# A change to a kernel

A Trainium2 kernel in raw Bass. Each change is traced through the code before it is run; then its result is given, and at the end why.

## The inputs

From the reference program:

~~~python
D_MODEL = 1024
BATCH = 1
SEQ = 512
DEPTH = 2
N_META = 16
BLOCK = 128
PAD = BLOCK - N_META
MLA_HEADS = 8
MLA_NOPE = 64
MLA_ROPE = 32
MLA_QK = MLA_NOPE + MLA_ROPE
MLA_V = 64
Q_LORA = 384
KV_LORA = 256
ROPE_BASE = 10000.0
FOX_HEADS = 8
FOX_DIM = 64
CONV_WIDTH = 3
D_FF = 4 * D_MODEL
EPS = 1e-6
NEG = -1e30
N_EVEN = (DEPTH + 1) // 2
N_ODD = DEPTH // 2
ATTN_SPLITS = (Q_LORA, KV_LORA, MLA_ROPE, FOX_HEADS * FOX_DIM, FOX_HEADS * FOX_DIM, FOX_HEADS * FOX_DIM, FOX_HEADS)
ATTN_IN = Q_LORA + KV_LORA + MLA_ROPE + 3 * FOX_HEADS * FOX_DIM + FOX_HEADS
MIX_OUT = MLA_HEADS * MLA_V + FOX_HEADS * FOX_DIM
DEPTH_2 = 1
D_MIX = D_MODEL
GDN_HEADS = 4
GDN_DK = 128
GDN_DV = 128
GDN_CHUNK = 64
CONV_K = 4
A_LOG_MIN = 1.0
A_LOG_MAX = 8.0
DIFF_HEADS = 4
DIFF_D = 64
ROPE_THETA = 10000.0
Q_BLOCK = 128
LAMBDA_STD = 0.1
SUBLN_EPS = 1e-5
GDN_QK = GDN_HEADS * GDN_DK
GDN_V = GDN_HEADS * GDN_DV
DIFF_QK = DIFF_HEADS * 2 * DIFF_D
DIFF_V = DIFF_HEADS * 2 * DIFF_D
def setup_inputs(seed=0):
    out = dict(first_inputs(seed))
    for name, value in second_inputs(seed + 1).items():
        if name != "x":
            out[name + "_2"] = value
    return out
def setup_inputs(seed=0):
    import zlib
    import numpy as np
    out = dict(_drawn_inputs(seed))
    spreads = {}
    factors = {'g_mix': 3.453,
     'g_mlp': 3.128,
     'g_cq': 8.0,
     'g_ckv': 8.0,
     'g_q_mla': 8.0,
     'g_k_mla': 8.0,
     'g_q_fox': 8.0,
     'g_k_fox': 8.0,
     'b_forget': 64.0,
     'w_norm_2': 4.822,
     'dt_bias_2': 8.0,
     'gdn_norm_w_2': 150.584,
     'q_norm_w_2': 8.0,
     'k_norm_w_2': 8.0,
     'lambda_q1_2': 8.0,
     'lambda_k1_2': 200.0,
     'lambda_q2_2': 3.367,
     'lambda_k2_2': 3.013,
     'subln_w_2': 194.619}
    for name, (base, spread) in spreads.items():
        noise = np.random.default_rng([zlib.crc32(name.encode()), seed]).standard_normal(out[name].shape)
        drawn = base * np.exp(spread * noise) if base else spread * noise
        out[name] = __import__('jax').numpy.asarray(drawn.astype(out[name].dtype))
    for name, factor in factors.items():
        out[name] = (out[name] * factor).astype(out[name].dtype)
    return out
~~~

## The kernel

This version passes the check below. Parts that the changes do not touch are left out, as marked.

~~~python
from contextlib import ExitStack
import numpy as np
import concourse.bass as bass
import concourse.mybir as mybir
F32 = mybir.dt.float32
F32R = mybir.dt.float32r
BF16 = mybir.dt.bfloat16
ALU = mybir.AluOpType
ACT = mybir.ActivationFunctionType
AX = mybir.AxisListType.X
D = 1024
P = 128
KC = D // P
META = 16
SEQ = 512
LEN = META + SEQ
WIN = META - 4
NW = LEN - WIN
# ... lines 19 to 24 left out
SHIFT_ROW = 40
# ... lines 26 to 90 left out
def in_psum(tile, width, rows=P, row0=0):
# ... lines 92 to 100 left out
        for s, step in enumerate(steps):
# ... lines 102 to 104 left out
        return sum(step[0] in kinds for step in self.steps[:s])
    def at(self, step):
        return self.steps.index(step)
def fox_ring():
    out = [("sm", 0), ("s", 1, 3), ("nt", 0), ("s", 1, 2), ("u", 0, 0), ("s", 1, 1), ("u", 0, 1), ("s", 1, 0), ("u", 0, 2), ("sm", 1),
           ("u", 0, 3), ("pm", 0), ("nt", 1), ("pv", 0)]
    for c in range(1, 4):
        body = [("u", c, 0), ("s", c + 1, 3), ("u", c, 1), ("s", c + 1, 2), ("u", c, 2), ("s", c + 1, 1), ("u", c, 3), ("s", c + 1, 0),
                ("sm", c + 1), ("pm", c), ("nt", c + 1), ("pv", c)]
        out += [x for x in body if x[1] < 4]
    return out
def mla_steps():
# ... lines 117 to 120 left out
    for h in range(8):
        tiles = [("tile", h, i) for i in range(5)]
        if h < 7:
            a = prep(h + 1)
            tiles = a[:2] + tiles[:1] + a[2:] + tiles[1:]
# ... lines 126 to 138 stand in the diff
        base = (nc.sbuf_base + 63) // 64 * 64
        end = nc.sbuf_usable_end
        place = {}
        def at(name, offset, shape, dtype=F32):
            size = int(np.prod(shape[1:])) * (2 if dtype is BF16 else 4)
            assert base + offset + size <= end, (name, base + offset + size - end)
            place[name] = offset + size
            return nc.alloc_sbuf_tensor_at(name, shape, dtype, offset=base + offset)
# ... lines 147 to 153 left out
        x_off = cursor[0]
        x_hi = take("x_hi", [P, KC, LEN], F32R)
        x_lo = take("x_lo", [P, KC, LEN], F32R)
        a_off = cursor[0]
        a_hi = take("a_hi", [P, KC, NW], F32R)
        a_lo = take("a_lo", [P, KC, NW], F32R)
        raw = take("raw", [P, 2, 2304])
# ... lines 161 to 163 left out
        tab = {}
# ... lines 165 to 184 left out
        shift_cols, own_rows = at("shift_cols", cursor[0], [P, 4, P]), at("own_rows", cursor[0] + 2048, [P, 8])
# ... lines 186 to 207 left out
        pt = at("p", x_off + 5 * LEN * 8 + 2 * 2 * LEN * 4, [P, 2, LEN])
# ... lines 209 to 213 left out
        ps = ctx.enter_context(nc.psum_tensor("ps", [P, 8, 512], F32))
        pair_of_banks = [ps[:, 2 * s:2 * s + 2, :] for s in range(4)]
        STAT = 3
        def sem(name):
            return ctx.enter_context(nc.semaphore(name))
# ... lines 219 to 319 left out
        def split_hi(act, t, dt=0):
# ... lines 321 to 324 left out
            dst = w_hi[:, t % 2, :].rearrange("q (k n) -> q k n", k=KC)[:, :, 0:w]
            act.activation(dst, panel_view(p)[:, :, o:o + w], ACT.Copy).then_inc(w_hi_ok, 1)
        def split_lo(dve, t, dt=0):
            p, o, w = tiles[t]
            dve.wait_ge(w_hi_ok, t + 1 + dt)
            hi = w_hi[:, t % 2, :].rearrange("q (k n) -> q k n", k=KC)[:, :, 0:w]
            lo = w_lo[:, t % 2, :].rearrange("q (k n) -> q k n", k=KC)[:, :, 0:w]
            dve.tensor_tensor(lo, panel_view(p)[:, :, o:o + w], hi.bitcast(F32), ALU.subtract).then_inc(w_lo_ok, 1)
# ... lines 333 to 335 left out
        def dense_tile(pe, t, hi, lo, width, dt=0, k_ready=None, order=range(KC)):
# ... lines 337 to 350 left out
        def norm_act(act, nm, c):
            f = nm.first
            nm.chunk_final(act, c)
            act.activation(x_hi[:, c, f:], h[:, c, f:], ACT.Copy, scale=col(*nm.gain(c))).then_inc(x_hi_ok, 1)
# ... lines 355 to 365 left out
        def norm_pool(pool, nm):
# ... lines 367 to 369 left out
            for c in range(KC):
                nm.chunk_final(pool, c)
                dst = acc if c == 0 else sq
                pool.tensor_tensor(dst[:, f:], h[:, c, f:], h[:, c, f:], ALU.mult).then_inc(sq_ok, 1)
# ... lines 374 to 388 left out
        def first_squares_act(act):
            for c in range(KC):
                if c >= 3:
                    act.wait_ge(first_sum, c - 2)
                dst = acc[:, :] if c == 0 else tmp[:, c % 2, :]
                act.activation(dst, h[:, c, :], ACT.Square).then_inc(first_sq, 1)
# ... lines 395 to 418 left out
        fv = sems("forget", "cleared min ln pos sum hi lo")
        v_turned, v_saved = sem("values_turned"), sem("values_saved")
        T_V = 2 + 8
# ... lines 422 to 429 left out
        def turn_values(pe, t0, n, blocks):
# ... lines 431 to 433 left out
            for j, (k0, cnt) in enumerate(blocks):
                c0 = k0 if len(blocks) == 5 else k0 - META
                src = tmp[:, (t0 + n) % 2, c0:c0 + cnt]
                dst = ps[:, 4 + n % 2, j * P:(j + 1) * P] if cnt == P else ps[0:cnt, 6, n % 2 * P:(n % 2 + 1) * P]
# ... lines 438 to 503 left out
        def in_proj_dve(dve):
# ... lines 505 to 511 left out
            for t in range(T_OUT0):
# ... lines 513 to 519 left out
                else:
                    dst = lat[:, 4, :] if t == 1 else z[:, t - 2, :] if t < 10 else tmp[:, t % 2, :] if t < T_V + 4 else lat[:, t - T_V - 4, :]
# ... lines 522 to 573 left out
                         "probs": ("tile", "t2"), "turned": ("tile", "t2"), "pt": ("tile", "t2"),
# ... lines 575 to 579 left out
            def wait(self, eng, what, n):
                if n > 0:
                    eng.wait_ge(self.s[what], self.base[what] + n)
# ... lines 583 to 596 left out
        def tile_pe(pe, ph, s, q, k, rows, buf, who, sel):
# ... lines 598 to 603 left out
            for b, c, k0 in halves(max(nk, 256)):
                dst = t[0:nq, b, 0:c]
# ... lines 606 to 638 left out
        def exp_act(act, ph, s):
# ... lines 640 to 644 left out
            dst = pt[0:nq, u % 2, 0:nk]
# ... lines 646 to 680 left out
            dve.tensor_scalar(pt[0:nq, u % 2, 0:nk], pt[0:nq, u % 2, 0:nk], r, None, ALU.mult).then_inc(ph.s["probs"], 1)
# ... lines 682 to 692 left out
        for n, step in enumerate(sum(fox_first, [])):
            fox_nth[step], fox_slot[step] = n, 3 - n % 2
        for n, step in enumerate(x for x in fox_order if x[0] != "pv"):
# ... lines 696 to 736 left out
        def pair_mask(pe, dst, left, right):
            rows, _, cols = dst.shape
# ... lines 739 to 805 left out
        def fox_values(pe, c):
# ... lines 807 to 811 left out
            for x in range(2):
                for j, (p0, n) in enumerate(((META, 512), (528, 400), (944, 272), (1216, 144), (928, META))):
                    rows = P if j < 4 else META
# ... lines 815 to 817 left out
        def fox_act(act):
            def probs(c, j):
                fox_full(act, "u", c, j)
                if c and j == 0:
                    act.wait_ge(fx["pv"], c)
                t = fox_bank("u", c, j)
                a, b = UNIT_COLS[j]
                if j == 1:
                    act.activation(prob[0:META, :, 928:944], t[0:META, :, 416:432], ACT.Exp)
                act.activation(prob[:, :, UNIT[j]:UNIT[j] + b - a], t[:, :, a:b], ACT.Exp).then_inc(fx["exp"], 1)
# ... lines 828 to 841 left out
            def out_hi(c):
# ... lines 843 to 853 left out
        def fox_largest_dve(dve, c, i):
            fox_full(dve, "s", c, i)
            nk = 512 if i == 3 else META + P * (i + 1)
            dst = fox_top[:, :] if i == 3 else shift_cols[:, c, SHIFT_ROW + i::64]
            dve.tensor_reduce(dst, fox_bank("s", c, i)[:, :, 0:nk], AX, ALU.max, negate=True).then_inc(fx["max"], 1)
        def fox_dve(dve):
# ... lines 860 to 867 left out
            def shift(c):
# ... lines 869 to 872 left out
                dst = shift_rows[:, META:].rearrange("p (i q) -> p i q", i=4)
# ... lines 874 to 1065 left out
        def mla_dve(dve):
            def turn(s):
# ... lines 1068 to 1094 left out
                if b[0] in ("mqn", "mkn"):
                    n = mla.before(("mqn", "mkn"), s - 3)
                    mla.wait(dve, "q_hi", n + 1)
                    if b[0] == "mqn":
                        hi, lo, x = q_hi[0:96, b[1] % 2, 0, :], q_lo[0:96, b[1] % 2, 0, :], qn[0:96, :]
                    else:
                        hi, lo, x = k_hi[0:96, b[1] % 2, :], k_lo[0:96, b[1] % 2, :], kn[0:96, :]
# ... lines 1102 to 1104 left out
        def add_dve_tile(dve, t, c, first, width, dt=0):
            dve.wait_ge(mm_done, t + 1 + dt)
            dst = h[:, c, first:]
            dve.tensor_tensor(like(dst, width), like(dst, width), in_psum(pair_of_banks[t % 2], width), ALU.add).then_inc(evicted, 1)
# ... lines 1109 to 1141 left out
        def mlp_act(act, nm, t0, n, nxt):
            def group(g, first, last):
                for j in range(8):
# ... lines 1145 to 1148 left out
                    act.activation(tmp[:, j % 2, 0:nm.width], tmp[:, j % 2, 0:nm.width], ACT.Square).then_inc(relu_sq, 1)
                    act.wait_ge(relu_sq, n * FF // P + j + 1 + 8 * g)
                    act.activation(a_hi[:, j, 0:nm.width], tmp[:, j % 2, 0:nm.width], ACT.Copy).then_inc(a_hi_ok, 1)
# ... lines 1152 to 1159 left out
        def mlp_dve(dve, nm, t0, n, nxt):
            dve.wait_ge(scale_ok, nm.n + 1)
            w, f = nm.width, nm.first
            def group(g, last):
                for j in range(8):
# ... lines 1165 to 1172 left out
                    dve.tensor_tensor(a_lo[:, j, 0:w], tmp[:, j % 2, 0:w], a_hi[:, j, 0:w].bitcast(F32), ALU.subtract).then_inc(a_lo_ok, 1)
# ... lines 1174 to 1183 left out
        def conv_pe(pe):
# ... lines 1185 to 1194 left out
            for j in range(8):
                if j == 0:
                    pe.wait_ge(cv["b_lo"], 7)
                dense_tile(pe, T_OUT1 + j, a_hi, a_lo, SEQ, k_ready=(lambda k: pe.wait_ge(cv["b_lo"], k + 1)) if j == 0 else None)
        def conv_act(act):
# ... lines 1200 to 1206 left out
            with act.Fori(0, 2) as i:
                for j in range(4):
                    split_hi(act, T_CONVB + j + 2, 4 * i)
                    act.wait_ge(cv["b_gated"], 4 * i + j + 1)
                    act.activation(a_hi[:, bass.ds(4 * i + j, 1), 0:SEQ], tmp[:, j % 2, 0:SEQ], ACT.Copy).then_inc(cv["b_hi"], 1)
# ... lines 1212 to 1249 left out
        off = {n: place[n] - s for n, s in (("w_hi", 8192), ("w_lo", 8192), ("raw", 2 * 2304 * 4), ("f_rows", LEN * 4), ("q_hi", 4 * LEN * 4))}
# ... lines 1251 to 1260 left out
        rows = at("rows", off["raw"], [P, 8, SEQ])
        in2 = sems("in2", "sig taps0 taps act mul params lam")
        def qk_a(c):
            return lat[:, c, 0:SEQ] if c < 6 else qk67[:, c - 6, :]
# ... lines 1265 to 1276 left out
        def in2_pe(pe):
            xh, xl = x_hi[:, :, META:], x_lo[:, :, META:]
            hooks = {0: x_ready(pe, norm4), 1: stat_at(pe, norm4, 2)}
            for t in range(T_QB, T_OUT2):
# ... lines 1281 to 1289 left out
                if t == T_QA:
                    pe.wait_ge(in2["params"], 1)
                    pe.wait_ge(v_saved, 8)
                    pe.matmul(ps[:, 4, 0:2], tab["ones"][0:64, :], small[0:64, 31:33], start=True, stop=True).then_inc(in2["lam"], 1)
# ... lines 1294 to 1298 left out
        def in2_act(act):
# ... lines 1300 to 1312 left out
            for t in range(T_QB, T_OUT2):
# ... lines 1314 to 1326 left out
                if t == T_QA:
                    act.wait_ge(in2["lam"], 1)
                    act.activation(small[:, 31:33], ps[:, 4, 0:2], ACT.Exp).then_inc(in2["lam"], 1)
                n = t - T_QA
                if 0 <= n < 12:
# ... lines 1332 to 1334 left out
                    act.activation((acc, sq)[n % 2][:, 0:SEQ], tmp[:, n % 2, 0:SEQ], ACT.Copy, scale=col("conv_w_2", n)).then_inc(in2["taps0"], 1)
                if t > T_Z:
                    sigmoid(t - T_Z - 1)
        def in2_dve(dve):
# ... lines 1339 to 1344 left out
            for t in range(T_QB, T_OUT2):
# ... lines 1346 to 1363 left out
                else:
                    dve.tensor_tensor(rows[0:4, 0, :], pair_of_banks[t % 2][0:4, 0, :], scale_bc[0:4, META:], ALU.mult)
                    dve.tensor_tensor(rows[0:4, 1, :], pair_of_banks[t % 2][32:36, 0, :], scale_bc[32:36, META:], ALU.mult).then_inc(evicted, 1)
# ... lines 1367 to 1392 left out
        gr = sems("rows", "sigmoid scan decays last turned saved")
        CH, NCH, GH = 64, SEQ // 64, 4
# ... lines 1395 to 1415 left out
        def rows_dve(dve, k):
            a_log, dt = small[0:4, 28:29], small[0:4, 29:30]
            if k == 1:
                dve.wait_ge(gr["sigmoid"], 1)
                dve.memset(MASK, 1.0)
                link(dve, "dve", dve.tensor_scalar(SOFT, row(1), dt, 0.0, ALU.add, ALU.max))
                dve.memset(rows[0:4, 5, 0::CH], 0.0)
                link(dve, "dve", dve.tensor_tensor(SOFT, SOFT, NEG_BEG, ALU.add))
                link(dve, "dve", dve.tensor_scalar(SOFT, SOFT, a_log, -1.0, ALU.mult, ALU.mult))
                link(dve, "dve", dve.tensor_tensor_scan(G, MASK, SOFT, 0.0, ALU.mult, ALU.add))
                dve.tensor_scalar(NEG_G, G, -1.0, None, ALU.mult).then_inc(gr["scan"], 1)
            elif k == 3:
                dve.wait_ge(gr["decays"], 1)
                dve.scalar_tensor_tensor(NEG_BEG, EG, -1.0, BETA, ALU.mult, ALU.mult).then_inc(gr["last"], 1)
            else:
                dve.wait_ge(gr["turned"], 1)
                dve.tensor_copy(gcol[:, :, :, :].rearrange("p a b c -> p (a b c)"), misc[:, 0:64]).then_inc(gr["saved"], 1)
        def rows_pe(pe):
# ... lines 1434 to 1438 left out
            ins.then_inc(gr["turned"], 1)
        class Signals:
            def __init__(self, prefix, names, older):
                self.s, self.base = {}, {}
                for n in names.split():
                    self.s[n], self.base[n] = older[n] if n in older else (sem(prefix + "_" + n), 0)
            def wait(self, eng, what, n):
                if n > 0:
                    eng.wait_ge(self.s[what], self.base[what] + n)
        finished = {n: (mla.s[n], mla.base[n] + mla.total(n)) for n in mla.s}
        finished.update({"sums": (fx["sums"], KC), "shift": (fx["shift"], 4), "o_two": (fx["o_done"], 4), "o_sum": (fx["inv"], 4),
                         "o_one": (fx["meta_out"], 4), "o_sq": (fx["meta_max"], 4), "l2_sq": (fx["squares"], KC)})
        dz = Signals("dif", "raw sums rot_a rot_b rot scales normed q_hi q_lo full max exp pv out_hi out_lo cleared "
                          "shift o_sum o_one o_two o_sq o_unit o_gated l2_sq l2_inv l2_normed", finished)
        dif_order = dif_ring()
        dif_first = {T_BA - 1: [("s", 0, 3), ("s", 0, 2)], T_BA: [("s", 0, 1), ("s", 0, 0)]}
        dif_where, dif_nth = {}, {}
        for n, step in enumerate(sum(dif_first.values(), [])):
            dif_nth[step], dif_where[step] = n, 3 - n % 2
# ... lines 1458 to 1473 stand in the diff
            return 1 + sum(x[0] == step[0] and n < dif_nth[step] for x, n in dif_nth.items())
        def dif_full(eng, *step):
            dz.wait(eng, "full", dif_nth[step] + 1)
        def dif_bank(*step):
            return pair_of_banks[dif_where[step]]
        def dif_take(pe, *step):
            order = sum(dif_first.values(), []) + [x for x in dif_order if x[0] != "pv"]
            older = [x for x in order[:order.index(step)] if dif_where[x] == dif_where[step]]
            if older and older[-1][0] == "nt":
                dz.wait(pe, "shift", older[-1][1] + 1)
            elif older and older[-1][0] == "rows":
# ... lines 1485 to 1491 stand in the diff
        def dif_parts(c, x, what, p0, n):
            r, i = fox_rows(x), c + (4 if what == "k" else 0)
            return fox_hi[r, i, p0:p0 + n], fox_lo[r, i, p0:p0 + n]
        def dif_raw_act(act, n):
# ... lines 1496 to 1498 left out
            act.activation(d_sq[n % 2][:, :], z[:, n, 0:SEQ], ACT.Square)
            act.activation(d_g[n % 2][:, :], z[:, n, 0:SEQ], ACT.Copy, scale=col("q_norm_w_2" if n < 4 else "k_norm_w_2")).then_inc(dz.s["raw"], 1)
        def dif_rotate_pe(pe, n):
            dz.wait(pe, "raw", n + 1)
# ... lines 1503 to 1506 left out
            pe.matmul(ps[:, b + 1, :], tab["pair"][:, :], d_sq[n % 2][:, :], start=True, stop=True).then_inc(dz.s["sums"], 1)
# ... lines 1508 to 1513 left out
        def dif_normed_dve(dve, n):
# ... lines 1515 to 1517 left out
            dve.tensor_tensor(d_sin[n % 2][:, :], ps[:, 4 + 2 * (n % 2), :], dif_sin[:, :], ALU.mult).then_inc(dz.s["rot_a"], 1)
# ... lines 1519 to 1524 left out
        def dif_hi_act(act, n):
            dz.wait(act, "normed", n + 1)
            act.activation(fox_hi[:, n, 0:SEQ], z[:, n, 0:SEQ], ACT.Copy).then_inc(dz.s["q_hi"], 1)
# ... lines 1528 to 1530 left out
        def dif_pool(pool):
            dz.wait(pool, "raw", 1)
            pool.memset(v_sum[:, :, :, P:P + 1], 1.0).then_inc(dz.s["cleared"], 1)
            dz.wait(pool, "cleared", 1)
            pool.memset(d_cols[:, :, :], 0.0).then_inc(dz.s["cleared"], 1)
# ... lines 1536 to 1538 left out
            for n in range(KC):
                dz.wait(pool, "raw", n + 1)
                dz.wait(pool, "rot", n - 1)
                pool.tensor_tensor(d_cos[n % 2][:, :], d_g[n % 2][:, :], dif_cos[:, :], ALU.mult).then_inc(dz.s["rot_b"], 1)
        def dif_step_pe(pe, step):
            kind, c = step[0:2]
            if kind == "pv":
                dif_values(pe, c, step[2])
                return
            dif_take(pe, *step)
            if kind == "rows":
                rows_pe(pe)
                return
            if kind in ("s", "u"):
                slot = dif_bank(*step)
                i = step[2]
                if kind == "u" and i == 0:
                    dz.wait(pe, "shift", c + 1)
                q0, nq, k0, nk = (P * i, P, 0, max(P * i + P, 2 * P)) if kind == "s" else (min(P * i, 2 * P), SEQ - min(P * i, 2 * P), P * i, P)
                last = 2 if kind == "s" else 3
                for n in range(last + 1):
                    if n == last:
                        if kind == "s":
                            pair_mask(pe, slot[:, :, q0:q0 + P], id_half, tri_half)
                        else:
                            pair_mask(pe, slot[:, :, k0 - q0:k0 - q0 + P], tri_half, id_half)
                    for x in range(2):
                        (qh, ql), (kh, kl) = dif_parts(c, x, "q", q0, nq), dif_parts(c, x, "k", k0, nk)
                        q = (qh, qh, ql, d_shift[fox_rows(x), q0:q0 + nq])[n]
                        k = (kh, kl, kh, ones_r[fox_rows(x), 0:P])[n]
                        if kind == "s":
                            ins = pe.matmul(slot[:, x, 0:nk], q, k, start=(n == 0), stop=(n == last))
                        else:
# ... lines 1572 to 1578 stand in the diff
            if kind == "ot":
                dz.wait(pe, "o_unit", c + 1)
                for i in range(4):
                    ins = pe.transpose(misc[:, i * P:(i + 1) * P], d_two[:, i, :], tab["ident"][:, :])
            ins.then_inc(dz.s["full"], 1)
        def sums_at(x, i):
            return (6 + x, (P + 4) * i) if i < 3 else (4, (P + 4) * x)
        def dif_values(pe, c, x):
            if x == 0:
                dz.wait(pe, "exp", dif_count("u", c, 3))
                dz.wait(pe, "o_two", c)
# ... lines 1590 to 1593 left out
            for i in range(4):
                b, o = sums_at(x, i)
                for j in range(i + 1):
                    p0 = D_UNIT[j] + P * (i - j)
                    ins = pe.matmul(ps[:, b, o:o + P + 1], d_prob[:, x, p0:p0 + P], v_sum[:, j, c, :], start=(j == 0), stop=(j == i))
# ... lines 1599 to 1605 stand in the diff
            def probs(c, j):
                dif_full(act, "u", c, j)
                if j == 0:
                    dz.wait(act, "pv", c)
                n, skip = SEQ - P * j, P if j == 3 else 0
                act.activation(d_prob[:, :, D_UNIT[j]:D_UNIT[j] + n], dif_bank("u", c, j)[:, :, skip:skip + n], ACT.Exp).then_inc(dz.s["exp"], 1)
            def one(c):
                dz.wait(act, "o_sum", c + 1)
                dz.wait(act, "o_two", c)
                for i in range(4):
                    b, o = sums_at(0, i)
                    ins = act.activation(d_one[:, i, :], ps[:, b, o:o + P], ACT.Copy, scale=small[:, 40 + i:41 + i])
                ins.then_inc(dz.s["o_one"], 1)
            def unit(c):
                dz.wait(act, "o_two", c + 1)
                for i in range(4):
                    ins = act.activation(d_one[:, i, :], d_two[:, i, :], ACT.Square, accum_out=small[:, 48 + i:49 + i])
# ... lines 1623 to 1625 left out
            def hi(c):
                dz.wait(act, "o_gated", c + 1)
                act.activation(a_hi[:, 4 + c, 0:SEQ], d_out[:, :], ACT.Copy).then_inc(dz.s["out_hi"], 1)
# ... lines 1629 to 1666 stand in the diff
                dz.wait(dve, "cleared", 3)
            dve.tensor_reduce(d_cols[:, c % 2, SHIFT_ROW + i::64], dif_bank("s", c, i)[:, :, 0:P * (i + 1)], AX, ALU.max, negate=True).then_inc(dz.s["max"], 1)
        def dif_dve(dve):
            dve.wait_ge(in2["mul"], 20)
            dve.wait_ge(in2["params"], 3)
            def shift(c):
                dif_full(dve, "nt", c)
# ... lines 1674 to 1680 stand in the diff
                dz.wait(dve, "o_one", c)
                dz.wait(dve, "o_two", c)
                r = small[:, 40:48].rearrange("p (x i) -> p x i", x=2)
                dve.reciprocal(r[:, :, 0:3], ps[:, 6:8, 0:3 * (P + 4)].rearrange("p x (i d) -> p x i d", i=3)[:, :, :, P])
                link(dve, "dve", dve.reciprocal(r[:, :, 3], ps[:, 4, P:2 * P + 5:P + 4]))
                dve.tensor_scalar(small[:, 44:48], small[:, 44:48], small[:, 30:31], None, ALU.mult).then_inc(dz.s["o_sum"], 1)
            def two(c):
                dz.wait(dve, "o_one", c + 1)
                dz.wait(dve, "o_sum", c + 1)
                if c:
                    dif_full(dve, "ot", c - 1)
                for i in range(4):
                    b, o = sums_at(1, i)
                    ins = dve.scalar_tensor_tensor(d_two[:, i, :], ps[:, b, o:o + P], small[:, 44 + i:45 + i], d_one[:, i, :], ALU.mult, ALU.add)
                ins.then_inc(dz.s["o_two"], 1)
            def unit(c):
                dz.wait(dve, "o_sq", c + 1)
                dve.tensor_tensor(d_two[:, :, :], d_two[:, :, :], small[:, 48:52].unsqueeze(2).broadcast_to([P, 4, P]), ALU.mult).then_inc(dz.s["o_unit"], 1)
            def gated_out(c):
                dif_full(dve, "ot", c)
                dz.wait(dve, "out_lo", c)
                dve.scalar_tensor_tensor(d_out[:, :], misc, col("subln_w_2"), gate[:, 4 + c, 0:SEQ], ALU.mult, ALU.mult).then_inc(dz.s["o_gated"], 1)
            def lo(c):
                dz.wait(dve, "out_hi", c + 1)
# ... lines 1705 to 1711 stand in the diff
                    sums(c - 1)
                if c < 3:
                    dif_largest_dve(dve, c + 1, 3)
                if c:
                    two(c - 1)
# ... lines 1717 to 1750 stand in the diff
        TM = at("gdn_T", z_end + 8192, [P, GH, SEQ])
        LT = at("gdn_LT", x_end, [P, GH, SEQ])
        AT = at("gdn_AT", x_end + 8192, [P, GH, SEQ])
# ... lines 1754 to 1761 left out
        assert b_off == place["lat"] and place["gdn_state"] <= place["k_lo"] and place["gdn_last"] <= x_off + 2 * KC * LEN * 4
# ... lines 1763 to 1765 left out
        A_bank, B_bank = (lambda h: ps[:, h, :]), (lambda h: ps[:, 4 + h, :])
# ... lines 1767 to 1773 left out
        def load_gdn_tables(sp):
            dz.wait(sp, "pv", 4)
# ... lines 1776 to 1799 stand in the diff
                ins.then_inc(gd.s["kq"], 1)
            for h in range(GH):
                gd.wait(pe, "dt", h + 1)
                for j in range(4):
                    t = slice(j * P, (j + 1) * P)
# ... lines 1805 to 1811 stand in the diff
                pe.matmul(A_bank(h), hsel[:, h * P:(h + 1) * P], EG, start=True, stop=True).then_inc(gd.s["row_pe"], 1)
            for h in range(GH):
                gd.wait(pe, "tt", h + 1)
                for j in range(4):
                    ins = pe.transpose(pblk(B_bank(h), j), blk(TT, h, j), tab["ident"][:, :])
                ins.then_inc(gd.s["t_pe"], 1)
            for i in range(1, 6):
                for h in range(GH):
# ... lines 1820 to 1822 left out
                    else:
                        gd.wait(pe, "lvl_dve", GH // 2 * (i - 1) + h - GH // 2 + 1)
# ... lines 1825 to 1872 left out
                gd.wait(pe, "o_sq", h + 1)
                pe.matmul(B_bank(h), tab["ones"][:, :], LB[:, h, :], start=True, stop=True).then_inc(gd.s["o_sum"], 1)
# ... lines 1875 to 1888 stand in the diff
                    ins = act.activation(blk(YY, h, j), pblk(A_bank(h), j), ACT.Exp, bias=gcolumn(negG, h, j))
                ins.then_inc(gd.s["dt"], 1)
            for h in range(GH):
                gd.wait(act, "row_pe", GH + h + 1)
                gd.wait(act, "qg", h + 1)
                act.activation(egl[:, h, :], A_bank(h)[:, CH - 1::CH], ACT.Copy).then_inc(gd.s["egl"], 1)
            for h in range(GH):
                gd.wait(act, "t_pe", h + 1)
                act.activation(TM[:, h, :], B_bank(h), ACT.Copy).then_inc(gd.s["t"], 1)
            for i in range(1, 6):
                for h in range(GH):
# ... lines 1900 to 1905 left out
                    act.activation(YY[:, h, :], A_bank(h), ACT.Copy).then_inc(gd.s["y"], 1)
            for h in range(GH):
                gd.wait(act, "wu_pe", 2 * h + 1)
                act.activation(TM[:, h, :], B_bank(h), ACT.Copy).then_inc(gd.s["wu"], 1)
                gd.wait(act, "wu_pe", 2 * h + 2)
                act.activation(YY[:, h, :], A_bank(h), ACT.Copy).then_inc(gd.s["wu"], 1)
            split_hi(act, T_OUT2)
            split_hi(act, T_OUT2 + 1)
            for h in range(GH):
                gd.wait(act, "o_pe", h + 1)
                act.activation(LB[:, h, :], A_bank(h), ACT.Square).then_inc(gd.s["o_sq"], 1)
            def save(h):
                gd.wait(act, "o_gated", h + 1)
                act.activation(a_hi[:, h, 0:SEQ], LB[:, h, :], ACT.Copy).then_inc(gd.s["o_hi"], 1)
# ... lines 1920 to 1929 left out
        def gdn_pool(pool):
            dz.wait(pool, "out_lo", 4)
            pool.wait_ge(s_tab3, 16 * 7)
            for i in range(6):
                for h in range(GH if i == 0 else GH // 2):
                    if i == 0:
                        gd.wait(pool, "lt", GH + h + 1)
                    elif i == 1:
# ... lines 1938 to 1942 left out
                    ins.then_inc(gd.s["lvl"], 1)
        def gdn_dve(dve):
# ... lines 1945 to 1956 stand in the diff
                gd.wait(dve, "kk", h + 1)
                dve.tensor_tensor(LT[:, h, :], A_bank(h), YY[:, h, :], ALU.mult).then_inc(gd.s["lt"], 1)
# ... lines 1959 to 1962 left out
            for h in range(GH):
                gd.wait(dve, "row_pe", GH + h + 1)
                dve.tensor_tensor(qk_a(h), qk_a(h), A_bank(h), ALU.mult).then_inc(gd.s["qg"], 1)
            for h in range(GH):
                gd.wait(dve, "lvl", h + 1)
                for j in range(4):
                    ins = dve.tensor_tensor(blk(TT, h, j), tab["ident"][:, :], blk(LB, h, j), ALU.subtract)
                ins.then_inc(gd.s["tt"], 1)
            def mask(i, h):
# ... lines 1972 to 1977 left out
                ins.then_inc(gd.s["lvl_dve"], 1)
# ... lines 1979 to 1994 left out
            for n in range(NCH):
                j, r0 = n // 2, CH * (n % 2)
                for h in range(GH):
                    vn, u = LT[r0:r0 + CH, h, j * P:(j + 1) * P], YY[r0:r0 + CH, h, j * P:(j + 1) * P]
                    if n == 0:
                        gd.wait(dve, "wu", 2 * h + 2)
                        gd.wait(dve, "lvl", GH + 5 * GH // 2)
                        gd.wait(dve, "lvl_dve", 5 * GH // 2)
# ... lines 2003 to 2018 left out
            def split(h):
                gd.wait(dve, "o_hi", h + 1)
                dve.tensor_tensor(a_lo[:, h, 0:SEQ], LB[:, h, :], a_hi[:, h, 0:SEQ].bitcast(F32), ALU.subtract).then_inc(gd.s["o_lo"], 1)
            for h in range(GH):
# ... lines 2023 to 2027 left out
                dve.tensor_tensor(o, o, gate[:, h, 0:SEQ], ALU.mult).then_inc(gd.s["o_gated"], 1)
                if h:
                    split(h - 1)
            split(GH - 1)
# ... lines 2032 to 2039 stand in the diff
                        gd.wait(pe, "o_lo", k + 1)
                if j < 2:
                    head = 2 * ((T_OUT2 + j) % 2)
                    gd.wait(pe, "o_scaled", head + 1)
                dense_tile(pe, T_OUT2 + j, a_hi, a_lo, SEQ, k_ready=ready if j == 0 else None, order=(4, 5, 6, 7, 0, 1, 2, 3))
# ... lines 2045 to 2058 left out
        def setup_sp(sp):
            sp.dma_start(meta_in[:, :], io["meta_tokens"]).then_inc(s_x[4], 16)
            sp.dma_start(tab["ident"][:, :], io["t_ident"]).then_inc(s_id, 16)
# ... lines 2062 to 2065 left out
            for src, c0 in vec_sources[VEC_ACT:]:
                name, r0, n, rows = src
                sp.dma_start(vec_rows[r0:r0 + n, c0:c0 + rows.shape[-1]], rows).then_inc(s_vec, 16)
# ... lines 2069 to 2105 left out
            pool.tensor_copy(id_r[:, :], tab["ident"][:, :])
# ... lines 2107 to 2110 left out
        def setup_pe(pe):
# ... lines 2112 to 2125 left out
            pe.transpose(ps[:, 5, 0:P], vec_rows, tab["ident"][:, :]).then_inc(vec_t, 1)
# ... lines 2127 to 2130 left out
        def setup_act(act):
            act.preload_act_table_set("natural_log_exp_and_others")
            act.wait_ge(s_vz, 1)
            for src, c0 in vec_sources[:VEC_ACT]:
                name, r0, n, rows = src
                act.dma_start(vec_rows[r0:r0 + n, c0:c0 + rows.shape[-1]], rows).then_inc(s_vec, 16)
            for n in range(0, 8, 2):
                act.wait_ge(x_t, n + 2)
                dst, src = place_x(n)
                act.activation(dst, src, ACT.Copy).then_inc(hx_a, 1)
            act.wait_ge(vec_ok, 3)
        def setup_dve(dve):
            dve.wait_ge(x_t, 1)
            dve.tensor_copy(h[:, :, 0:META], ps[:, 4, 0:P].rearrange("q (c t) -> q c t", c=KC)).then_inc(hx_d, 1)
            for n in range(1, 8, 2):
                dve.wait_ge(x_t, n + 2)
                dst, src = place_x(n)
                dve.tensor_copy(dst, src).then_inc(hx_d, 1)
            dve.wait_ge(vec_t, 1)
            dve.tensor_copy(vec[:, :], ps[:, 5, 0:P]).then_inc(vec_ok, 1)
# ... lines 2151 to 2166 left out
        def out_evict(eng, which):
            for n in range(8):
                j, hf = divmod(n, 2)
                if which == "act":
                    eng.wait_ge(out_t, n + 1)
                    eng.activation(y[:, j, hf * 512:hf * 512 + 512], ps[:, 4 + n % 4, :], ACT.Copy).then_inc(out_ev, 1)
# ... lines 2173 to 2179 left out
        def _(sp):
# ... lines 2181 to 2188 left out
            mla.wait(sp, "raw", 8)
            mla.wait(sp, "raw_k", 8)
# ... lines 2191 to 2276 left out
~~~

## The check

Each version is built for the chip and then run in the instruction-level simulator with its race detector on. The run must end, and the outputs must be finite and agree with the reference within bounds. A version can fail by a data race, a semaphore race, a deadlock, NaN or inf, wrong values, a read of memory that it has not written, or a refusal by the build. The simulator fills memory that was never written with NaN and refuses most reads of bytes that still belong to an earlier tile.

## Change 1, to the kernel above

~~~diff
--- before.py
+++ after.py
@@ -126,13 +126,13 @@
         out += tiles
     return out
 def dif_ring():
-    out = [("nt", 0), ("s", 1, 3), ("s", 1, 2), ("u", 0, 0), ("s", 1, 1), ("u", 0, 1), ("s", 1, 0), ("u", 0, 2), ("ln", 0), ("u", 0, 3),
-           ("ln", 1), ("pv", 0, 0), ("nt", 1), ("pv", 0, 1)]
+    out = [("nt", 0), ("s", 1, 3), ("s", 1, 2), ("u", 0, 0), ("s", 1, 1), ("u", 0, 1), ("ln", 0), ("s", 1, 0), ("u", 0, 2), ("u", 0, 3),
+           ("pv", 0, 0), ("ln", 1), ("nt", 1), ("pv", 0, 1)]
     for c in range(1, 4):
-        body = [("u", c, 0), ("s", c + 1, 3), ("u", c, 1), ("ln", 2 * c), ("s", c + 1, 2), ("u", c, 2), ("ln", 2 * c + 1), ("s", c + 1, 1),
-                ("u", c, 3), ("ot", c - 1), ("s", c + 1, 0), ("pv", c, 0), ("nt", c + 1), ("pv", c, 1)]
-        out += [x for x in body if x[1] < 4 or x[0] == "ln"]
-    return out + [("rows", 0), ("ot", 3)]
+        body = [("u", c, 0), ("s", c + 1, 3), ("u", c, 1), ("ln", 2 * c), ("s", c + 1, 2), ("u", c, 2), ("rows", 2 * c), ("s", c + 1, 1),
+                ("u", c, 3), ("ot", c - 1), ("s", c + 1, 0), ("pv", c, 0), ("ln", 2 * c + 1), ("nt", c + 1), ("pv", c, 1)]
+        out += [x for x in body if x[1] < 4 or x[0] == "ln" or x == ("rows", 6)]
+    return [x for x in out if x[0] != "rows" or x[1] == 6] + [("ot", 3)]
 def program(nc, io, out):
     ctx = ExitStack()
     with ctx:
@@ -1458,16 +1458,18 @@
         for step in dif_order:
             if step[0] in ("s", "u"):
                 dif_where[step] = sum(x[0] in ("s", "u") for x in dif_nth if x not in sum(dif_first.values(), [])) % 2
-            if step[0] in ("nt", "ln", "ot", "rows"):
+            if step[0] in ("ln", "ot", "rows"):
                 dif_where[step] = "misc"
+            if step[0] == "nt":
+                dif_where[step] = "turned"
             if step[0] != "pv" and step[0] != "rows":
                 dif_nth[step] = len(dif_nth)
-        misc = ps[:, 5, :]
+        misc, max_rows = ps[:, 5, :], ps[:, 4, 264:392]
         d_prob = at("d_prob", x_off, [P, 2, 1280])
         d_shift = at("d_shift", x_off + 10240, [P, SEQ], F32R)
         d_one, d_two = at("d_one", x_off + 12288, [P, 4, P]), at("d_two", x_off + 14336, [P, 4, P])
         d_out = at("d_out", x_off + 16384, [P, SEQ])
-        l2_in, l2_scale = at("l2_in", x_off + 18432, [P, 2, SEQ]), at("l2_scale", x_off + 22528, [P, 2, SEQ])
+        l2_in, l2_scale = [at(n, a_off + KC * NW * 4 + b, [P, 2, SEQ]) for n, b in (("l2_scale", 0), ("l2_in", 4096))][::-1]
         d_cols = at("d_cols", spare + 4096, [P, 2, P])
         D_UNIT = (0, 512, 896, 1152)
         def dif_count(*step):
@@ -1485,7 +1487,7 @@
                 pe.wait_ge(gr["saved"], 1)
             elif older:
                 dz.wait(pe, {"s": "max", "u": "exp", "ln": "l2_inv", "ot": "o_gated"}[older[-1][0]], dif_count(*older[-1]))
-            elif dif_where[step] == "misc":
+            elif dif_where[step] in ("misc", "turned"):
                 dz.wait(pe, "max", 4)
             elif dif_where[step] < 2:
                 pe.wait_ge(evicted, T_OUT2)
@@ -1572,7 +1574,7 @@
                             ins = pe.matmul(slot[:, x, 0:nq], k, q, start=(n == 0), stop=(n == last))
             if kind == "nt":
                 dz.wait(pe, "max", 4 * c + 4)
-                ins = pe.transpose(misc[:, 0:P], d_cols[:, c % 2, :], tab["ident"][:, :])
+                ins = pe.transpose(max_rows, d_cols[:, c % 2, :], tab["ident"][:, :])
             if kind == "ln":
                 dz.wait(pe, "l2_sq", c + 1)
                 ins = pe.matmul(misc, tab["ones"][:, :], l2_in[:, c % 2, :], start=True, stop=True)
@@ -1599,7 +1601,7 @@
             if x:
                 ins.then_inc(dz.s["pv"], 1)
         def dif_pe(pe):
-            for step in dif_order:
+            for step in dif_order[:-1]:
                 dif_step_pe(pe, step)
         def dif_act(act):
             act.wait_ge(in2["mul"], 20)
@@ -1629,38 +1631,41 @@
             def l2_square(n):
                 if n >= 2:
                     dif_full(act, "ln", n - 2)
-                act.activation(l2_in[:, n % 2, :], qk_a(n), ACT.Square).then_inc(dz.s["l2_sq"], 1)
+                act.activation(l2_in[:, n % 2, :], qk_a((n + 4) % KC), ACT.Square).then_inc(dz.s["l2_sq"], 1)
             def l2_inverse(n):
                 dif_full(act, "ln", n)
                 dz.wait(act, "l2_normed", n - 1)
                 r = l2_scale[:, n % 2, :]
                 link(act, "act", act.activation(r, misc, ACT.Ln, bias=tab["zeros"][:, 0:1]))
                 act.activation(r, r, ACT.Exp, scale=-0.5).then_inc(dz.s["l2_inv"], 1)
+            l2_square(0)
+            l2_square(1)
             for c in range(4):
                 probs(c, 0)
                 if c:
                     one(c - 1)
-                l2_square(2 * c)
                 probs(c, 1)
-                l2_square(2 * c + 1)
                 if c:
                     unit(c - 1)
                 else:
                     rows_act(act, 0)
                 probs(c, 2)
                 l2_inverse(2 * c)
+                probs(c, 3)
                 if c:
-                    l2_inverse(2 * c + 1)
-                    probs(c, 3)
                     hi(c - 1)
-                else:
-                    probs(c, 3)
-                    l2_inverse(2 * c + 1)
+                if c < 3:
+                    l2_square(2 * c + 2)
+                l2_inverse(2 * c + 1)
+                if c < 3:
+                    l2_square(2 * c + 3)
                 if c == 1:
                     rows_act(act, 2)
             one(3)
             unit(3)
-            hi(3)
+        def dif_last_act(act):
+            dz.wait(act, "o_gated", 4)
+            act.activation(a_hi[:, 7, 0:SEQ], d_out[:, :], ACT.Copy).then_inc(dz.s["out_hi"], 1)
         def dif_largest_dve(dve, c, i):
             dif_full(dve, "s", c, i)
             if c == 0 and i == 3:
@@ -1674,7 +1679,7 @@
                 if c:
                     dif_full(dve, "u", c - 1, 3)
                 dst = d_shift[:, :].rearrange("p (i q) -> p i q", i=4)
-                dve.tensor_tensor(dst, misc[:, 0:P].unsqueeze(1).broadcast_to([P, 4, P]), own_rows[:, 0:4].unsqueeze(2).broadcast_to([P, 4, P]),
+                dve.tensor_tensor(dst, max_rows.unsqueeze(1).broadcast_to([P, 4, P]), own_rows[:, 0:4].unsqueeze(2).broadcast_to([P, 4, P]),
                                   ALU.mult).then_inc(dz.s["shift"], 1)
             def sums(c):
                 dz.wait(dve, "pv", c + 1)
@@ -1705,7 +1710,7 @@
                 dve.tensor_tensor(a_lo[:, 4 + c, 0:SEQ], d_out[:, :], a_hi[:, 4 + c, 0:SEQ].bitcast(F32), ALU.subtract).then_inc(dz.s["out_lo"], 1)
             def l2_normed(n):
                 dz.wait(dve, "l2_inv", n + 1)
-                dve.scalar_tensor_tensor(qk_a(n), qk_a(n), P ** -0.5 if n < 4 else 1.0, l2_scale[:, n % 2, :], ALU.mult, ALU.mult).then_inc(dz.s["l2_normed"], 1)
+                dve.scalar_tensor_tensor(qk_a((n + 4) % KC), qk_a((n + 4) % KC), P ** -0.5 if n >= 4 else 1.0, l2_scale[:, n % 2, :], ALU.mult, ALU.mult).then_inc(dz.s["l2_normed"], 1)
             shift(0)
             for c in range(4):
                 if c:
@@ -1717,34 +1722,34 @@
                 if c < 3:
                     dif_largest_dve(dve, c + 1, 2)
                 if c:
+                    l2_normed(2 * c - 1)
                     unit(c - 1)
-                    l2_normed(2 * c)
                 if c < 3:
                     dif_largest_dve(dve, c + 1, 1)
+                if c == 3:
+                    rows_dve(dve, 5)
                 if c:
                     gated_out(c - 1)
                 if c < 3:
                     dif_largest_dve(dve, c + 1, 0)
-                if c == 0:
-                    l2_normed(0)
                 if c < 3:
                     shift(c + 1)
-                l2_normed(2 * c + 1)
+                l2_normed(2 * c)
                 if c:
                     lo(c - 1)
                 if c < 2:
                     rows_dve(dve, 2 * c + 1)
             sums(3)
             two(3)
-            rows_dve(dve, 5)
+            l2_normed(7)
             unit(3)
             gated_out(3)
             lo(3)
-        gd = Signals("gdn", "lvl_dve turned scaled x2 dt_pe dt kq at kk "
+        gd = Signals("gdn", "lvl_dve turned turned_v scaled scaled_v x2 dt_pe dt kq at kk "
                          "lt row_pe qg egl lvl tt t_pe t y_pe y d_pe dt_new_pe tnew ttnew wu_pe wu w_pe vn "
                          "upd_pe state o_pe o_sq o_sum o_inv o_scaled o_gated o_hi o_lo",
                      {"o_sq": (lt["squares"], 5), "o_sum": (lt["sums"], 5), "o_inv": (lt["scales"], 2), "o_scaled": (lt["normed"], 5),
-                      "turned": finished["turned"], "dt": finished["probs"], "at": finished["recip"], "x2": finished["scales_k"]})
+                      "turned": finished["turned"], "turned_v": finished["pt"], "scaled_v": finished["raw_k"], "dt": finished["probs"], "at": finished["recip"], "x2": finished["scales_k"]})
         LEVELS = (1, 2, 4, 8, 16, 32)
         z_end, x_end, b_off = r_off, x_off, r_off + (KC + 6) * LEN * 4
         TT = at("gdn_TT", z_end, [P, GH, SEQ])
@@ -1776,24 +1781,31 @@
             for i, n in enumerate(("gdn_neg",) + tuple(f"gdn_lvl{b}" for b in LEVELS)):
                 sp.dma_start(gmask[:, i, :], io["t_" + n]).then_inc(s_tab3, 16)
         def gdn_pe(pe):
-            dz.wait(pe, "l2_normed", 8)
+            dz.wait(pe, "l2_normed", 4)
+            dz.wait(pe, "exp", 16)
             for h in range(GH):
                 for j in range(4):
                     ins = pe.transpose(pblk(A_bank(h), j), qk_a(4 + h)[:, j * P:(j + 1) * P], tab["ident"][:, :])
                 ins.then_inc(gd.s["turned"], 1)
+            dif_step_pe(pe, ("ot", 3))
+            dz.wait(pe, "o_two", 4)
+            for h in (0, 2, 3, 1):
+                if h == 1:
+                    dz.wait(pe, "o_gated", 4)
                 for j in range(4):
                     ins = pe.transpose(pblk(B_bank(h), j), va[:, h, j * P:(j + 1) * P], tab["ident"][:, :])
-                ins.then_inc(gd.s["turned"], 1)
+                ins.then_inc(gd.s["turned_v"], 1)
+            dz.wait(pe, "l2_normed", 8)
             pe.wait_ge(s_tab3, 16 * 7)
             for h in range(GH):
-                gd.wait(pe, "scaled", 2 * h + 1)
+                gd.wait(pe, "scaled", h + 1)
                 gd.wait(pe, "x2", h + 1)
                 pe.matmul(A_bank(h), hsel[:, h * P:(h + 1) * P], G, start=True, stop=False)
                 for j in range(4):
                     ins = pe.matmul(pblk(A_bank(h), j), tab["ident"][:, :], gmask[:, 0, :], start=False, stop=(j == 3))
                 ins.then_inc(gd.s["dt_pe"], 1)
-            for h in range(GH):
-                gd.wait(pe, "scaled", 2 * h + 2)
+            for h in (0, 2, 3, 1):
+                gd.wait(pe, "scaled_v", (1, 4, 2, 3)[h])
                 for j in range(4):
                     t = slice(j * P, (j + 1) * P)
                     ins = pe.matmul(pblk(B_bank(h), j), qk_a(4 + h)[:, t], qk_a(h)[:, t], start=True, stop=True)
@@ -1805,7 +1817,7 @@
                     ins = pe.matmul(pblk(A_bank(h), j), qk_a(4 + h)[:, t], qk_a(4 + h)[:, t], start=True, stop=True)
                 ins.then_inc(gd.s["kk"], 1)
             for h in range(GH):
-                gd.wait(pe, "at", h + 1)
+                gd.wait(pe, "at", (1, 4, 2, 3)[h])
                 pe.matmul(B_bank(h), hsel[:, h * P:(h + 1) * P], BETA, start=True, stop=True).then_inc(gd.s["row_pe"], 1)
             for h in range(GH):
                 gd.wait(pe, "lt", h + 1)
@@ -1875,14 +1887,16 @@
         def gdn_act(act):
             act.wait_ge(gr["saved"], 1)
             for h in range(GH):
-                gd.wait(act, "turned", 2 * h + 1)
+                gd.wait(act, "turned", h + 1)
                 for j in range(4):
                     ins = act.activation(blk(KDEC, h, j), pblk(A_bank(h), j), ACT.Copy, scale=gcolumn(kd_c, h, j))
                 ins.then_inc(gd.s["scaled"], 1)
-                gd.wait(act, "turned", 2 * h + 2)
+            dif_last_act(act)
+            for n, h in enumerate((0, 2, 3, 1)):
+                gd.wait(act, "turned_v", n + 1)
                 for j in range(4):
                     ins = act.activation(blk(X1, h, j), pblk(B_bank(h), j), ACT.Copy, scale=gcolumn(beta_c, h, j))
-                ins.then_inc(gd.s["scaled"], 1)
+                ins.then_inc(gd.s["scaled_v"], 1)
             for h in range(GH):
                 gd.wait(act, "dt_pe", h + 1)
                 for j in range(4):
@@ -1945,12 +1959,12 @@
             dz.wait(dve, "out_lo", 4)
             dve.wait_ge(gr["saved"], 1)
             for h in range(GH):
-                gd.wait(dve, "scaled", 2 * h + 1)
+                gd.wait(dve, "turned", h + 1)
                 for j in range(4):
                     ins = dve.tensor_scalar(blk(X2, h, j), pblk(A_bank(h), j), gcolumn(nbeg_c, h, j), None, ALU.mult)
                 ins.then_inc(gd.s["x2"], 1)
-            for h in range(GH):
-                gd.wait(dve, "kq", h + 1)
+            for n, h in enumerate((0, 2, 3, 1)):
+                gd.wait(dve, "kq", n + 1)
                 gd.wait(dve, "dt", h + 1)
                 dve.tensor_tensor(AT[:, h, :], B_bank(h), YY[:, h, :], ALU.mult).then_inc(gd.s["at"], 1)
             for h in range(GH):
@@ -2032,8 +2046,8 @@
         def second_pe(pe):
             in2_pe(pe)
             dif_pe(pe)
+            gdn_pe(pe)
             dz.wait(pe, "out_lo", 4)
-            gdn_pe(pe)
             for j in range(8):
                 def ready(k):
                     if k < GH:
~~~

### Trace

1. Hunks in order.
- `dif_ring`: moves `ln` steps and puts `("rows", 6)` inside c=3; `("ot", 3)` stays last.
- `dif_where` and `max_rows`: `nt` moves from bank 5 to bank 4, columns 264:392. `l2_scale`/`l2_in` move to the `a_lo` area.
- `dif_take`: the first `nt` also waits `max` 4. The transpose target becomes `max_rows`.
- `dif_pe` drops its last step.
- `dif_act`: squares and inverses reordered, head (n+4)%8; `hi(3)` becomes `dif_last_act`.
- `shift`, `l2_normed` and `dif_dve`: new source, index and order; `rows_dve(5)` moves to c=3.
- `gd`: new `turned_v` and `scaled_v` on the finished `pt` and `raw_k` semaphores.
- `gdn_pe`, `gdn_act`, `gdn_dve`: K turned early, V in order 0,2,3,1, X2 waits `turned`.
- `second_pe`: the `out_lo` wait moves behind `gdn_pe`.

2. Ring by hand. c=0: nt0, s13, s12, u00, s11, u01, ln0, s10, u02, u03, pv00, ln1, nt1, pv01. The s/u sequence is as before, so slot parity is unchanged. For c=1, `("rows", 2)` survives the inner filter by `x[1] < 4`, but the return drops it. c=3 gives u30, u31, ln6, u32, rows6, u33, ot2, pv30, ln7, pv31, then ot3. `rows` has no `dif_nth`, and its PE branch returns before `full` is incremented, so the counts match.

3. Bank 5 chain. ln0 waits `max` 4, ln1 waits `l2_inv` 1, and ln2 waits `l2_inv` 2. At c=3, ln6 waits `l2_inv` 6, rows6 waits 7, ot2 waits `gr["saved"]`, ln7 waits `o_gated` 3, and ot3 waits `l2_inv` 8. Each names the reader of the previous occupant.

4. Deadlock, first trip. ACT squares 0 and 1 first, so ln0 and ln1 have input. `l2_inverse(0)` lets ln1 run; nt1 needs `max` 8 from DVE's four c=1 reductions, which precede `shift(1)`. `l2_normed(0)` follows with `l2_inv` 1. Middle trip, c=2: ACT `l2_inverse(4)` needs `l2_normed` 3, given by `l2_normed(2)` at the end of DVE c=1. `l2_inverse(5)` needs 4, given by `l2_normed(3)` after `two(1)`; that waits `l2_inv` 4 from ACT's c=1 trip. ln4 needs `l2_sq` 5, issued in ACT c=1. No cycle.

5. Last trip. DVE does `unit(2)`, then `rows_dve(5)` waiting `turned` from PE rows6, which sits before ot2; `gated_out(2)` follows. `rows_dve(3)` ran in c=1 and `rows_act(act, 2)` too. The printed part of `rows_pe` shows no backward wait; its opening lines are left out. Then `two(3)`, `l2_normed(7)`, `unit(3)`, and `gated_out(3)` on ot3. PE reaches ot3 after K turns that need only `l2_normed` 4 and `exp` 16. `lo(3)` needs `out_hi` 4, from `dif_last_act` after the KDEC loop, which needs only `saved` and `turned`. It terminates.

6. Which heads does `l2_normed` 4 cover? n=0..3 gives `qk_a(4..7)`, the keys, with factor 1.0. n=4..7 gives `qk_a(0..3)` with P**-0.5. The K transposes read keys; kq matmuls come behind `dz.wait(pe, "l2_normed", 8)`. The values are right.

7. l2 buffers. `a_lo` begins at a_off + 8*516*4 = a_off+16512. The pair takes bytes 0..8192 of it; `a_lo[:, 4]` starts at 4*2064 = 8256. So `lo(0..3)` never touches them. `a_lo[:, 0..3]` is written by `split(h)` much later on DVE, after its own `l2_normed` reads. `l2_in` slot reuse waits `dif_full(act, "ln", n - 2)`; `l2_scale` reuse waits `l2_normed` n-1. Whether a left-out table such as `gmask` shares these bytes cannot be read.

8. `max_rows` in bank 4. The sums there use columns 0:129 and 132:261, so 264:392 is byte-disjoint. nt(c+1) waits `shift` c+1 for the former reader. Starting pv(c,1) clears written-bits over bank 4, not data; pv(c,0)'s group is finished by then, and `max_rows` is never accumulated. Values survive.

9. Bank conflict there? After nt(c+1), PE proceeds to pv(c,1), whose i=3 group writes bank 4, while DVE `shift(c+1)` reads it. No printed wait orders them; four lines of `dif_values` are left out. The Trainium skill's PSUM page calls such simultaneous access a collision even at disjoint columns. Six matmuls for i=0..2 come first, in banks 7, so overlap needs a late DVE. `turn_values` alternates `n % 2` halves of bank 6, which looks like the same sharing, but its waits are left out. This remains an open risk, not a certain fault.

10. ACT and DVE both read `A_bank(h)`: X2 now waits only `turned`. Can it meet KDEC? DVE starts X2 after `lo(3)`, which waits `out_hi` 4. ACT increments that behind all four KDEC heads on its in-order queue, at `dif_last_act(act)`. The old ordering is kept through another semaphore.

11. B banks. Banks 4, 6 and 7 are written after `o_two` 4, which follows `one(3)` (through `o_one`) and `sums(3)`. Bank 5 is B_bank(1), written after ot3 is read, `o_gated` 4. A banks 0..3 held the u slots, whose last reader is `exp` 16, and the s slots, whose maxima preceded it.

12. Order 0,2,3,1. Indices (1,4,2,3)[h] give h0→1, h1→4, h2→2, h3→3, correct for `scaled_v` and `at`; `kq` is n+1 in the same order with `dt` h+1. `dt_pe` waits `scaled` h+1 and `x2` h+1, both readers of A_bank(h).

13. Reused semaphores. `pt` and `raw_k` are not in the dz name list, and `gd.base` adds their totals. SP's `mla.wait(sp, "raw_k", 8)` is for the earlier phase and its full count is reached before gdn. The printed lines give no rival increment.

14. Early KDEC and X1 writes. `d_two` and `d_out` (x_off+14336 to 18432) are still live, while 18432 to 26624, 8192 bytes, was just vacated, exactly one [P, 4, 512] fp32 tensor. KDEC and X1 addresses are left out. `d_prob` is safe: K turns follow pv31 on PE. Moving `out_lo` is harmless for the output matmuls, still waited before `dense_tile`.

15. Weighing: counts, indices and reader waits close. The riskiest new access is DVE reading `max_rows` in bank 4 beside pv(c,1); bytes are closed by `ps[:, 4, 264:392]`, the bank only by timing. The next is the unseen placement of KDEC and X1. The forecast is a pass, with a bank conflict as the leading alternative.

Verdict before the run: it passes the check (chance of passing: 73 in 100).

### Result

The version failed with a data race.

~~~text
PsumBankConflict: PSUM bank conflict (core 0): DVE READ(ps) and the earlier PE WRITE(ps) both use PSUM bank 4, partitions 0-31, and nothing orders them: the earlier instruction is PE instruction #9152 and engine DVE is only synchronized with PE instructions through #9142.
Prior Instruction I-8119 :  PE Matmult out=[dt.float32@ps_set+2180:[[4096, 128], [1, 129]]] in=[dt.float32@v_sum_108_set+1548:[[2064, 128], [1, 129]], dt.float32@d_prob_129_set+2432:[[2560, 128], [1, 128]]] start_tensor_calc=False stop_tensor_calc=True tile_size=(128, 128) tile_position=(0, 0)  update:S[fox_pv]++1
Current Instruction I-13862 : DVE TensorTensor wait:S[fox_full]>=138 out=[dt.float32r@d_shift_130_set:[[512, 128], [1, 512]]] in=[dt.float32@ps_set+2312:[[4096, 128], [0, 4], [1, 128]], dt.float32@own_rows_79_set:[[8, 128], [1, 4], [0, 128]]] op=AluOpType.mult  update:S[fox_shift]++1
~~~

## Why change 1 failed

Another version passed the same check. Against the failing version (the hunks that bear on the fault; 7 others are left out):

~~~diff
--- before.py
+++ after.py
@@ -1458,18 +1458,17 @@
         for step in dif_order:
             if step[0] in ("s", "u"):
                 dif_where[step] = sum(x[0] in ("s", "u") for x in dif_nth if x not in sum(dif_first.values(), [])) % 2
-            if step[0] in ("ln", "ot", "rows"):
+            if step[0] in ("nt", "ln", "ot", "rows"):
                 dif_where[step] = "misc"
-            if step[0] == "nt":
-                dif_where[step] = "turned"
             if step[0] != "pv" and step[0] != "rows":
                 dif_nth[step] = len(dif_nth)
-        misc, max_rows = ps[:, 5, :], ps[:, 4, 264:392]
+        misc = ps[:, 5, :]
         d_prob = at("d_prob", x_off, [P, 2, 1280])
         d_shift = at("d_shift", x_off + 10240, [P, SEQ], F32R)
         d_one, d_two = at("d_one", x_off + 12288, [P, 4, P]), at("d_two", x_off + 14336, [P, 4, P])
         d_out = at("d_out", x_off + 16384, [P, SEQ])
-        l2_in, l2_scale = [at(n, a_off + KC * NW * 4 + b, [P, 2, SEQ]) for n, b in (("l2_scale", 0), ("l2_in", 4096))][::-1]
+        l2_in = at("l2_in", x_off + 18432, [P, 2, SEQ])
+        l2_scale = [at("l2_scale0", x_off + 22528, [P, SEQ]), at("l2_scale1", off["raw"] + 16384, [P, SEQ])]
         d_cols = at("d_cols", spare + 4096, [P, 2, P])
         D_UNIT = (0, 512, 896, 1152)
         def dif_count(*step):
@@ -1574,7 +1573,7 @@
                             ins = pe.matmul(slot[:, x, 0:nq], k, q, start=(n == 0), stop=(n == last))
             if kind == "nt":
                 dz.wait(pe, "max", 4 * c + 4)
-                ins = pe.transpose(max_rows, d_cols[:, c % 2, :], tab["ident"][:, :])
+                ins = pe.transpose(misc[:, 0:P], d_cols[:, c % 2, :], tab["ident"][:, :])
             if kind == "ln":
                 dz.wait(pe, "l2_sq", c + 1)
                 ins = pe.matmul(misc, tab["ones"][:, :], l2_in[:, c % 2, :], start=True, stop=True)
@@ -1679,7 +1677,7 @@
                 if c:
                     dif_full(dve, "u", c - 1, 3)
                 dst = d_shift[:, :].rearrange("p (i q) -> p i q", i=4)
-                dve.tensor_tensor(dst, max_rows.unsqueeze(1).broadcast_to([P, 4, P]), own_rows[:, 0:4].unsqueeze(2).broadcast_to([P, 4, P]),
+                dve.tensor_tensor(dst, misc[:, 0:P].unsqueeze(1).broadcast_to([P, 4, P]), own_rows[:, 0:4].unsqueeze(2).broadcast_to([P, 4, P]),
                                   ALU.mult).then_inc(dz.s["shift"], 1)
             def sums(c):
                 dz.wait(dve, "pv", c + 1)
~~~

The rule is in the message: two engines in one PSUM bank and quadrant need an order, whatever their bytes. The change puts the transpose result in `ps[:, 4, 264:392]`. The ring issues `("nt", c + 1)` and then `("pv", c, 1)`, and `sums_at` sends i=3 of that product to bank 4, column 132.

The numbers fit c=0. 2180 is 4*512+132, 2312 is 4*512+264, and v_sum offset 1548 is j=3, c=0. PE #9142 would be the transpose of `("nt", 1)`; the ten matmuls of pv(0,1) (1+2+3+4) end at #9152. DVE `shift(1)` waits only for `full`, incremented by that transpose. `sums(0)`, which waits for `pv`, comes later in the DVE queue.

The repair returns `nt` to `misc`, bank 5, in the `dif_where`, transpose and `shift` hunks. pv(c,1) writes only banks 7 and 4, and later users of bank 5 wait for `shift` through `dif_take`. That cures the conflict.

A chip can be harmed. The PSUM page reports error 1004 and wrong data for overlapping accesses of one bank and quadrant, disjoint columns included. Whether they overlap depends on timing (not run).

The trace in hindsight. Step 9 found the exact pair, then called it "an open risk, not a certain fault" because "overlap needs a late DVE". It assumed that duration counts. The check asks only whether something orders the accesses, and `shift` waits for `full` alone.

The four left-out lines of `dif_values` were treated as possible cover. They are unchanged from the kernel where `nt` wrote `misc`, bank 5, and pv(c,1) then had no reason to wait for `shift`; that made a guard improbable. Step 9's comparison with `turn_values` supplied no ordering.

Step 15 says the bank is closed "only by timing" and still forecasts a pass, although its own finding is an unordered pair of accesses to one bank.

The recounts of steps 3, 4 and 12 hold. Step 14's doubt about KDEC and X1 named no fault. The passing version moves the l2 buffers back to x_off+18432, with one half at `off["raw"] + 16384`, and it passed.

To carry over. When a PSUM result moves into spare columns of a shared bank, list every engine's accesses to that bank and quadrant before, between and after its write and its read, and require an order for each cross-engine pair. Disjoint columns and expected timing close nothing.
